# A change to a kernel

A Trainium2 kernel in Tile. Each change is traced through the code before it is run; then its result is given, and at the end why.

## The inputs

From the reference program:

~~~python
D_MODEL = 1024
BATCH = 1
SEQ = 512
DEPTH = 1
N_META = 16
NORM_EPS = 1e-6
SSM_WIDTH = D_MODEL // 2
SSM_GROUP = 16
SSM_GROUPS = SSM_WIDTH // SSM_GROUP
SSM_STATE = 64
ML_WIDTH = D_MODEL
ML_HEADS = 4
ML_HEAD_DIM = ML_WIDTH // ML_HEADS
ML_CHUNK = 64
ML_CONV = 4
ML_QKV_BLOCK = 4
PEER_HEADS = 8
PEER_NKEYS = 128
PEER_EXPERTS = PEER_NKEYS * PEER_NKEYS
PEER_TOPK = 16
PEER_QDIM = 256
PEER_HALF = PEER_QDIM // 2
PEER_TOKEN_BLOCK = 256
IN_COLS = SSM_WIDTH + 2 * ML_WIDTH + 2 * D_MODEL
kernel_name = "hybrid_s5_mlstm_peer_block"
~~~

The reference program's inputs, by name, type and shape:

~~~text
x: float32 [1, 512, 1024]
meta_tokens: float32 [16, 1024]
norm1_g: float32 [1, 1024]
w_in: float32 [1, 1024, 4608]
ssm_a_re: float32 [1, 32, 64]
ssm_a_im: float32 [1, 32, 64]
ssm_log_dt: float32 [1, 32]
ssm_b_re: float32 [1, 32, 64, 16]
ssm_b_im: float32 [1, 32, 64, 16]
ssm_c_re: float32 [1, 32, 16, 64]
ssm_c_im: float32 [1, 32, 16, 64]
ssm_d: float32 [1, 512]
ssm_w_glu: float32 [1, 512, 512]
ssm_b_glu: float32 [1, 512]
w_ssm_out: float32 [1, 512, 1024]
ml_conv_w: float32 [1, 4, 1024]
ml_conv_b: float32 [1, 1024]
ml_wq: float32 [1, 256, 4, 4]
ml_wk: float32 [1, 256, 4, 4]
ml_wv: float32 [1, 256, 4, 4]
ml_w_if: float32 [1, 3072, 8]
ml_b_if: float32 [1, 8]
ml_norm_g: float32 [1, 1024]
ml_skip: float32 [1, 1024]
w_ml_out: float32 [1, 1024, 1024]
w_out: float32 [1, 1024, 1024]
norm2_g: float32 [1, 1024]
peer_w_q: float32 [1, 1024, 2048]
peer_sub_keys: float32 [1, 8, 2, 128, 128]
peer_u: float32 [1, 16384, 1024]
peer_v: float32 [1, 16384, 1024]
final_norm_g: float32 [1024]
~~~

## The kernel

This version passes the check below. Parts that the changes do not touch are left out, as marked.

~~~python
import math
from contextlib import ExitStack
import numpy as np
import concourse.bass as bass
import concourse.tile as tile
from concourse import mybir
from concourse.masks import make_identity
from concourse._compat import with_exitstack
F32 = mybir.dt.float32
F32R = mybir.dt.float32r
BF16 = mybir.dt.bfloat16
I32 = mybir.dt.int32
U32 = mybir.dt.uint32
AF = mybir.ActivationFunctionType
OP = mybir.AluOpType
AX = mybir.AxisListType
PSUM = bass.MemoryType.PSUM
DRAM = bass.MemoryType.DRAM
P = 128
D = 1024
NK = D // P
NM = 16
S = 512
T = NM + S
NT = S // P
EPS = 1e-6
G = 32
NP_ = G // 2
CH = 16
L = 8
NC_ = T // L
NCR = S // L
H = 4
DH = 256
PH = 8
NKEY = 128
TOPK = 16
NSEG = 2 * PH
NEG = -3.0e38
CNT = [TOPK // (a + 1) for a in range(TOPK)]
NCAND = sum(CNT)
PAR = (("a_re", 16), ("a_im", 16), ("log_dt", 16), ("b_re", 256), ("b_im", 256), ("c_re", 256), ("c_im", 256),
       ("b_glu", 4), ("conv_w", 32), ("conv_b", 8), ("w_if", 192), ("mnorm_g", 8), ("skip", 8),
       ("wqkv", 192))
TWO_PI = 2.0 * math.pi
MAGIC = 12582912.0
def f32(ap):
    return ap.bitcast(F32)
@with_exitstack
def tile_hybrid_block(ctx: ExitStack, tc: tile.TileContext, a: dict, out: bass.AP, dbg: dict | None = None):
    nc = tc.nc
    V, A, PE, GP, SY = nc.vector, nc.scalar, nc.tensor, nc.gpsimd, nc.sync
    def dump(name, ap):
        if dbg is not None and name in dbg:
            SY.dma_start(dbg[name], ap)
    cst = ctx.enter_context(tc.tile_pool(name="cst", bufs=1))
    dram = ctx.enter_context(tc.tile_pool(name="dram", bufs=1, space=DRAM))
    ident = cst.tile([P, P], F32, name="ident")
    make_identity(nc, ident)
    def split(hi, lo, src, eng=V):
        A.activation(hi, src, AF.Copy)
        eng.tensor_tensor(lo, src, f32(hi), op=OP.subtract)
    def mm3(ps, lh, ll, rh, rl, first, last):
        PE.matmul(ps, lh, rh, start=first, stop=False)
        PE.matmul(ps, lh, rl, start=False, stop=False)
        return PE.matmul(ps, ll, rh, start=False, stop=last)
    def rsqrt_cols(pool, ms, n, tag):
        e = pool.tile([P, n], F32, name=f"{tag}e", tag=f"{tag}e")
        V.tensor_scalar(e, ms, EPS, None, op0=OP.add)
        s = pool.tile([P, n], F32, name=f"{tag}s", tag=f"{tag}s")
        A.activation(s, e, AF.Sqrt)
        r = pool.tile([P, n], F32, name=f"{tag}r", tag=f"{tag}r")
        V.reciprocal(r, s)
        t = pool.tile([P, n], F32, name=f"{tag}t", tag=f"{tag}t")
        V.tensor_tensor(t, r, r, op=OP.mult)
        V.tensor_tensor(t, t, e, op=OP.mult)
        V.tensor_scalar(t, t, -0.5, 1.5, op0=OP.mult, op1=OP.add)
        o = pool.tile([P, n], F32, name=f"{tag}o", tag=f"{tag}o")
        V.tensor_tensor(o, r, t, op=OP.mult)
        return o
    h2d = dram.tile([S, D], F32, name="h2d")
    x0 = cst.tile([P, D], F32, name="x0")
    xnp = ctx.enter_context(tc.tile_pool(name="xnp", bufs=4))
    xh, xl = front(tc, a, dbg, cst, dram, xnp, ident, h2d, x0, dump, split, mm3, rsqrt_cols)
    peer(tc, a, out, dbg, cst, dram, xh, xl, ident, h2d, x0, dump, split, mm3, rsqrt_cols)
def front(tc, a, dbg, cst, dram, xnp, ident, h2d, x0, dump, split, mm3, rsqrt_cols):
    nc = tc.nc
    V, A, PE, GP, SY = nc.vector, nc.scalar, nc.tensor, nc.gpsimd, nc.sync
    es = ExitStack()
    with es:
        lng = es.enter_context(tc.tile_pool(name="lng", bufs=1))
        wp = es.enter_context(tc.tile_pool(name="wp", bufs=2))
        sm = es.enter_context(tc.tile_pool(name="sm", bufs=1))
        ps = es.enter_context(tc.tile_pool(name="ps", bufs=4, space=PSUM))
        pt = es.enter_context(tc.tile_pool(name="pt", bufs=4, space=PSUM))
        phase = {}
        nblk = [0]
        def half(name, slot, shape=(P, 4, T), dt=F32):
            pool = phase["pool"] if slot[0] == "p" else lng
            return pool.tile(list(shape), dt, tag=slot, name=name)
        def pmm(name, shape=(P, 512)):
            return ps.tile(list(shape), F32, tag="mm", name=name)
        def ptr(name, shape=(P, 512)):
            return pt.tile(list(shape), F32, tag="tr", name=name)
        def quart(name, shape=(P, 2, T), dt=F32):
            return phase["q"].tile(list(shape), dt, tag="q", name=name)
        def wblock(src, name, nk=NK):
            raw = wp.tile([P, NK, P], F32, tag="wraw", name=f"{name}_w", bufs=2)
            SY.dma_start(raw[:, :nk], src)
            hi = wp.tile([P, NK, P], F32R, tag="whi", name=f"{name}_h")
            lo = wp.tile([P, NK, P], F32R, tag="wlo", name=f"{name}_l")
            nblk[0] += 1
            split(hi[:, :nk], lo[:, :nk], raw[:, :nk], GP if nblk[0] % 2 and nblk[0] > 12 else V)
            return hi, lo
        def small(name, shape, src=None, eng=None, dt=F32):
            t = sm.tile(list(shape), dt, name=name)
            if src is not None:
                (eng or GP).dma_start(t, src)
            return t
        def tt(o, x, y, op, eng=V):
            eng.tensor_tensor(o, x, y, op=op)
        p5 = ExitStack()
        g1x = half("g1x", "mix0", (P, 2, D))
        g1 = g1x[:, 0]
        xg = []
        for i in range(0, NT, 2):
            t = half(f"x{i}", f"xct{i // 2}", (P, 2, D))
            for j in range(2):
                (SY, A)[j].dma_start(t[:, j], a["x"][(i + j) * P:(i + j + 1) * P, :])
                xg.append(t[:, j])
        xg.insert(0, g1x[:NM, 1])
        A.dma_start(xg[0], a["meta"])
        A.dma_start(g1, a["g1"].to_broadcast([P, D]))
        par = sm.tile([P, sum(n for _, n in PAR)], F32, name="par")
        SY.dma_start(par, a["par"])
        pv, o = {}, 0
        for nm, n in PAR:
            pv[nm] = par[:, o:o + n]
            o += n
        lam_r, lam_i, ldt, bglu, convb, mng, msk = (pv[n] for n in (
            "a_re", "a_im", "log_dt", "b_glu", "conv_b", "mnorm_g", "skip"))
        b_r, b_i, c_r, c_i = (pv[n].rearrange("p (q c) -> p q c", c=CH) for n in ("b_re", "b_im", "c_re", "c_im"))
        convw = pv["conv_w"].rearrange("p (k j) -> p k j", j=4)
        wqkv = pv["wqkv"].rearrange("p (n k d) -> p n k d", n=6, d=4)
        wif = pv["w_if"].rearrange("p (k g) -> p k g", g=8)
        bif = small("bif", (H, 2), a["b_if"], A)
        phase["pool"] = p5.enter_context(tc.tile_pool(name="p5", bufs=1))
        s5p = half("s5p", "pE", (P, 8, NP_, CH))
        nc_i, bb_r, bb_i, bt = (s5p[:, n] for n in range(4))
        bmask = small("bmask", (P, 32, 4))
        GP.memset(bmask, 1.0)
        GP.affine_select(bmask, bmask, pattern=[[-4, 32], [0, 4]], compare_op=OP.is_ge, fill=0.0, base=0,
                         channel_multiplier=1)
        GP.affine_select(bmask, bmask, pattern=[[4, 32], [0, 4]], compare_op=OP.is_ge, fill=0.0, base=3,
                         channel_multiplier=-1)
        def blockdiag(o, n, b0, nb, eng=GP):
            sh = [P, nb, 32, 4]
            tt(o.rearrange("p b (n d) -> p b n d", d=4), wqkv[:, n, b0:b0 + nb].unsqueeze(2).to_broadcast(sh),
               bmask.unsqueeze(1).to_broadcast(sh), OP.mult, eng)
        wg = small("wg", (P, 16, 36))
        V.memset(wg, 0.0)
        pg = ptr("wgp", (P, 16, 8))
        bdt = []
        for n in range(3):
            if n < 2:
                t2 = half(f"bdt{n}", f"xmt{n}", (P, 2, NK, P))
            t = t2[:, n // 2]
            blockdiag(t, 3 + n, 0, NK)
            bdt.append(t)
        def sp(name, shape=(P, NP_)):
            return sm.tile(list(shape), F32, name=name)
        dts = sp("dts")
        A.activation(dts, ldt, AF.Exp)
        ar, th = sp("ar"), sp("th")
        tt(ar, lam_r, dts, OP.mult)
        tt(th, lam_i, dts, OP.mult)
        mag = sp("mag")
        A.activation(mag, ar, AF.Exp)
        nn = sp("nn")
        V.tensor_scalar(nn, th, 1.0 / TWO_PI, MAGIC, op0=OP.mult, op1=OP.add)
        V.tensor_scalar(nn, nn, MAGIC, None, op0=OP.subtract)
        r = sp("red")
        c1, c2 = 6.28125, float(np.float32(0.0019350051879882812))
        c3 = TWO_PI - c1 - c2
        V.scalar_tensor_tensor(r, nn, -c1, th, op0=OP.mult, op1=OP.add)
        V.scalar_tensor_tensor(r, nn, -c2, r, op0=OP.mult, op1=OP.add)
        V.scalar_tensor_tensor(r, nn, -c3, r, op0=OP.mult, op1=OP.add)
        PI_ = float(np.nextafter(np.float32(math.pi), np.float32(0)))
        V.tensor_scalar(r, r, PI_, -PI_, op0=OP.min, op1=OP.max)
        sn, cs, rab = sp("sn"), sp("cs"), sp("rab")
        A.activation(sn, r, AF.Sin)
        A.activation(rab, r, AF.Abs)
        V.tensor_scalar(rab, rab, -1.0, math.pi / 2, op0=OP.mult, op1=OP.add)
        A.activation(cs, rab, AF.Sin)
        pw_r, pw_i = sp("pw_r", (P, NP_, L + 1)), sp("pw_i", (P, NP_, L + 1))
        V.memset(pw_r[:, :, 0], 1.0)
        V.memset(pw_i[:, :, 0], 0.0)
        tt(pw_r[:, :, 1], mag, cs, OP.mult)
        tt(pw_i[:, :, 1], mag, sn, OP.mult)
        tmp = sp("ptmp", (P, NP_, 4))
        def cmul(o_r, o_i, x_r, x_i, y_r, y_i, t, eng=V):
            tt(o_r, x_r, y_r, OP.mult, eng)
            tt(t, x_i, y_i, OP.mult, eng)
            tt(o_r, o_r, t, OP.subtract, eng)
            tt(o_i, x_r, y_i, OP.mult, eng)
            tt(t, x_i, y_r, OP.mult, eng)
            tt(o_i, o_i, t, OP.add, eng)
        for n in (1, 2, 4):
            sh = [P, NP_, n]
            cmul(pw_r[:, :, n + 1:2 * n + 1], pw_i[:, :, n + 1:2 * n + 1], pw_r[:, :, 1:n + 1], pw_i[:, :, 1:n + 1],
                 pw_r[:, :, n:n + 1].to_broadcast(sh), pw_i[:, :, n:n + 1].to_broadcast(sh), tmp[:, :, :n])
        l2, t1, fr, fi, am1 = sp("l2"), sp("t1"), sp("fr"), sp("fi"), sp("am1")
        tt(l2, lam_r, lam_r, OP.mult)
        tt(t1, lam_i, lam_i, OP.mult)
        tt(l2, l2, t1, OP.add)
        V.reciprocal(l2, l2)
        V.tensor_scalar(am1, pw_r[:, :, 1], -1.0, None, op0=OP.add)
        tt(fr, am1, lam_r, OP.mult)
        tt(t1, pw_i[:, :, 1], lam_i, OP.mult)
        tt(fr, fr, t1, OP.add)
        tt(fr, fr, l2, OP.mult)
        tt(fi, pw_i[:, :, 1], lam_r, OP.mult)
        tt(t1, am1, lam_i, OP.mult)
        tt(fi, fi, t1, OP.subtract)
        tt(fi, fi, l2, OP.mult)
        sh = [P, NP_, CH]
        cmul(bb_r, bb_i, b_r, b_i, fr.unsqueeze(2).to_broadcast(sh), fi.unsqueeze(2).to_broadcast(sh), bt)
        ss = small("ss", (P, NT + 1))
        V.memset(ss, float(D))
        sqt = half("sqt", "mix1", (P, 2, D))
        for i in range(NT + 1):
            n = P if i else NM
            sq = sqt[:, i % 2]
            A.activation(sq[:n], xg[i][:n], AF.Square, scale=1.0 / math.sqrt(D), accum_out=ss[:n, i:i + 1])
        rstd = rsqrt_cols(sm, ss, NT + 1, "n1")
        xnh = [xnp.tile([P, 4, T], F32R, tag="xn", name=f"xnh{j}") for j in range(2)]
        xnl = [xnp.tile([P, 4, T], F32R, tag="xn", name=f"xnl{j}") for j in range(2)]
        for i in range(NT + 1):
            n = P if i else NM
            c0 = NM + (i - 1) * P if i else 0
            V.scalar_tensor_tensor(xg[i][:n], xg[i][:n], rstd[:n, i:i + 1], g1[:n], op0=OP.mult, op1=OP.mult)
            for j in range(2):
                p = ptr(f"xt{i}{j}", (P, 4, P))
                for k in range(4):
                    PE.transpose(p[:, k, :n], xg[i][:n, (4 * j + k) * P:(4 * j + k + 1) * P], ident[:n, :n])
                split(xnh[j][:, :, c0:c0 + n], xnl[j][:, :, c0:c0 + n], p[:, :, :n])
        def proj(hi, lo, ps_, rhs, nk=NK):
            for k in range(nk):
                rh, rl = rhs(k)
                mm3(ps_, hi[:, k], lo[:, k], rh, rl, k == 0, k == nk - 1)
        ut = half("ut", "mix1", (P, 4, L, NC_))
        ud = dram.tile([G * CH, L, NC_], F32, name="ud")
        for b in range(4):
            hi, lo = wblock(a["w_in"][b], f"wu{b}")
            for n0, n1 in ((0, 34), (34, NC_)):
                p = pmm(f"u{b}{n0}", (P, L, n1 - n0))
                proj(hi, lo, p, lambda k: [x[k // 4][:, k % 4, n0 * L:n1 * L].rearrange("p (c t) -> p t c", t=L)
                                           for x in (xnh, xnl)])
                A.copy(ut[:, b, :, n0:n1], p)
            SY.dma_start(ud[b * P:(b + 1) * P], ut[:, b])
        for b in range(NK):
            PE.matmul(pg[:, b], bdt[0][:, b], wif[:, b], start=True, stop=False)
            PE.matmul(pg[:, b], bdt[1][:, b], wif[:, 8 + b], start=False, stop=True)
            PE.matmul(pg[:, 8 + b], bdt[2][:, b], wif[:, 16 + b], start=True, stop=True)
        V.tensor_copy(wg[:, :, 0:4], pg[:, :, 0:4])
        V.tensor_copy(wg[:, :, 32:36], pg[:, :, 4:8])
        V.tensor_scalar(nc_i, c_i, -1.0, None, op0=OP.mult)
        w1 = [half(f"w1{x}", f"pA{x}", (P, NP_, L, CH)) for x in "ri"]
        l3 = [half(f"l3{x}", f"pC{x}", (P, NP_, L, CH)) for x in "ri"]
        sh = [P, NP_, CH]
        for j in range(L):
            e = L - 1 - j
            cmul(w1[0][:, :, j], w1[1][:, :, j], bb_r, bb_i, pw_r[:, :, e].unsqueeze(2).to_broadcast(sh),
                 pw_i[:, :, e].unsqueeze(2).to_broadcast(sh), s5p[:, 4 + j % 2 + 2 * (j >= 5)], V if j < 5 else GP)
        for j in range(L):
            tb2 = s5p[:, 6 + j % 2]
            x_r, x_i = pw_r[:, :, j + 1].unsqueeze(2).to_broadcast(sh), pw_i[:, :, j + 1].unsqueeze(2).to_broadcast(sh)
            tt(l3[0][:, :, j], c_r, x_r, OP.mult, GP)
            tt(tb2, c_i, x_i, OP.mult, GP)
            tt(l3[0][:, :, j], l3[0][:, :, j], tb2, OP.subtract, GP)
            tt(l3[1][:, :, j], c_r, x_i, OP.mult, GP)
            tt(tb2, nc_i, x_r, OP.mult, GP)
            tt(l3[1][:, :, j], tb2, l3[1][:, :, j], OP.subtract, GP)
        xmt = [half(f"xmt{j}", f"xmt{j}") for j in range(2)]
        xct = [half(f"xct{j}", f"xct{j}") for j in range(2)]
        def xmconv(b):
            hi, lo = wblock(a["w_in"][4 + b], f"wx{b}")
            xm, xc = xmt[b // 4][:, b % 4], xct[b // 4][:, b % 4]
            for h in range(2):
                p = pmm(f"xm{b}{h}", (P, T // 2))
                proj(hi, lo, p, lambda k: [x[k // 4][:, k % 4, h * 264:(h + 1) * 264] for x in (xnh, xnl)])
                A.copy(xm[:, h * 264:(h + 1) * 264], p)
            V.tensor_scalar(xc, xm, convw[:, b, 3:4], convb[:, b:b + 1], op0=OP.mult, op1=OP.add)
            for s_ in (1, 2, 3):
                V.scalar_tensor_tensor(xc[:, s_:], xm[:, :T - s_], convw[:, b, 3 - s_:4 - s_], xc[:, s_:],
                                       op0=OP.mult, op1=OP.add)
            sg = half(f"silu{b}", "mix0", (P, T))
            A.activation(sg, xc, AF.Sigmoid)
            tt(xc, xc, sg, OP.mult)
        for b in range(4):
            xmconv(b)
        l1 = [half(f"l1{x}", f"pB{x}", (P, NP_, P)) for x in "ri"]
        for x in range(2):
            for q in range(4):
                p = ptr(f"l1p{x}{q}", (P, 4, P))
                for k in range(4):
                    PE.transpose(p[:, k], w1[x][:, 4 * q + k].rearrange("p l c -> p (l c)"), ident)
                A.copy(l1[x][:, 4 * q:4 * q + 4], p)
        gkd = half("gk", "pF", (P, 4, NP_, 2, CH))
        gk, gd_ = gkd[:, 0], gkd[:, 1]
        GP.memset(gkd[:, 2:], 0.0)
        for g in range(2):
            for x, c_ in enumerate((c_r, nc_i)):
                GP.tensor_copy(gkd[g * 64:(g + 1) * 64, 2 + x, :, g], c_[g * 64:(g + 1) * 64])
        A.dma_start(gd_.rearrange("p q g c -> p (q g c)"), a["ssm_d"].to_broadcast([P, G * CH]))
        for g in range(2):
            GP.affine_select(gd_[:, :, g], gd_[:, :, g], pattern=[[0, NP_], [-1, CH]], compare_op=OP.is_equal, fill=0.0,
                             base=-(L - 1) * CH, channel_multiplier=1)
        ug = half("ug", "mix1", (P, G, NC_))
        for t_ in range(L):
            (SY, A)[t_ % 2].dma_start(ug[t_ * CH:(t_ + 1) * CH], ud[:, t_, :].rearrange("(g c) n -> c g n", c=CH))
        vs = half("vs", "pE", (P, NC_, 2, NP_))
        for x in range(2):
            for q0, q1 in ((0, 7), (7, 14), (14, 16)):
                p = ptr(f"v{x}{q0}", (P, 7, NC_))
                for pr in range(q0, q1):
                    for g in range(2):
                        PE.matmul(p[g * 64:(g + 1) * 64, pr - q0], l1[x][:, pr, g * 64:(g + 1) * 64], ug[:, 2 * pr + g],
                                  start=True, stop=True)
                A.copy(vs[:, :, x, q0:q1].rearrange("p n q -> p q n"), p[:, :q1 - q0])
        gp_ = ptr("gk", (P, NP_, 2, CH))
        for b in range(4, NK):
            for pr in range(4 * (b - 4), 4 * (b - 3)):
                for x in range(2):
                    PE.matmul(gp_[:, pr], w1[x][:, pr].rearrange("p l c -> p (l c)"), gkd[:, 2 + x, pr],
                              start=x == 0, stop=x == 1)
            xmconv(b)
        tt(gk, gp_, gd_, OP.add)
        l2t = [half(f"l2t{j}", f"pD{j}", (P, G // 2, L, CH)) for j in range(2)]
        for j in range(2):
            V.memset(l2t[j], 0.0)
        for t_ in range(L):
            n = CH * (t_ + 1)
            for j in range(2):
                SY.dma_start(l2t[j][0:n, :, t_], gk[P - n:P, 8 * j:8 * j + 8].rearrange("p q g c -> p (q g) c"))
        st = half("st", "pBi", (P, NC_ - 1, 2, NP_))
        a8r = pw_r[:, :, L].unsqueeze(1).to_broadcast([P, 2, NP_])
        a8i = sp("a8i", (P, 2, NP_))
        V.tensor_scalar(a8i[:, 0], pw_i[:, :, L], -1.0, None, op0=OP.mult)
        V.tensor_copy(a8i[:, 1], pw_i[:, :, L])
        V.tensor_copy(st[:, 0], vs[:, 0])
        sc1, sc2 = sp("sc1", (P, 2, NP_)), sp("sc2", (P, 2, NP_))
        for n in range(1, NC_ - 1):
            tt(sc1, a8r, st[:, n - 1], OP.mult)
            tt(sc2[:, 0], a8i[:, 0], st[:, n - 1, 1], OP.mult)
            tt(sc2[:, 1], a8i[:, 1], st[:, n - 1, 0], OP.mult)
            tt(sc1, sc1, vs[:, n], OP.add)
            tt(st[:, n], sc1, sc2, OP.add)
        ys = half("ys", "pBr", (P, G, NCR))
        for q in range(2):
            for par in range(2):
                p = ptr(f"y{q}{par}", (P, 8, NCR))
                s_ = slice(par * 64, (par + 1) * 64)
                for i in range(8):
                    g = 16 * q + 2 * i + par
                    PE.matmul(p[:, i], l2t[g // 16][:, g % 16].rearrange("p l c -> p (l c)"), ug[:, g, 2:],
                              start=True, stop=False)
                    for x in range(2):
                        PE.matmul(p[:, i], l3[x][s_, g // 2].rearrange("p l c -> p (l c)"), st[s_, 1:, x, g // 2],
                                  start=False, stop=x == 1)
                A.copy(ys[:, 16 * q:16 * q + 16].rearrange("p (i r) n -> p r i n", r=2)[:, par], p)
        yd = dram.tile([L, G, CH, NCR], F32, name="yd")
        yt = half("yt", "pAr", (P, 4, L, NCR))
        for t_ in range(L):
            (SY, A)[t_ % 2].dma_start(yd[t_].rearrange("g c n -> c g n"), ys[t_ * CH:(t_ + 1) * CH])
        for t_ in range(L):
            (SY, A)[t_ % 2].dma_start(yt[:, :, t_], yd[t_].rearrange("(q g) c n -> (g c) q n", q=4))
        mix = [half(f"mix{j}", f"mix{j}", (P, 4, S)) for j in range(2)]
        for b in range(NK):
            hi, lo = wblock(a["w_in"][20 + b], f"wgs{b}")
            p = pmm(f"gs{b}")
            proj(hi, lo, p, lambda k: [x[k // 4][:, k % 4, NM:] for x in (xnh, xnl)])
            A.activation(mix[b // 4][:, b % 4], p, AF.Sigmoid)
        dump("ys_pre", yt)
        yg = half("yg", "pCr", (P, 4, S))
        A.activation(yg, yt.rearrange("p q l n -> p q (l n)"), AF.Gelu_apprx_tanh)
# ... lines 387 to 390 left out
        for b in range(4):
            hi, lo = wblock(a["w_glu"][b], f"wglu{b}", 4)
            p = pmm(f"glu{b}")
            proj(hi, lo, p, lambda k: [ygh[:, k], ygl[:, k]], 4)
            sg = half(f"sglu{b}", ("pBr", "pBi")[b % 2], (P, S))
            A.activation(sg, p, AF.Sigmoid, bias=bglu[:, b:b + 1])
            tt(yg[:, b], yg[:, b], sg, OP.mult)
            split(y2h[:, b], y2l[:, b], yg[:, b])
        dump("ys_glu", yg)
        for b in range(NK):
            hi, lo = wblock(a["w_ssm_out"][b], f"wso{b}", 4)
            p = pmm(f"so{b}", (P, L, NCR))
            proj(hi, lo, p, lambda k: [y2h[:, k], y2l[:, k]], 4)
            mv = mix[b // 4][:, b % 4].rearrange("p (n l) -> p l n", l=L)
            tt(mv, p, mv, OP.mult)
        p5.close()
        pm_ = ExitStack()
        phase["pool"] = pm_.enter_context(tc.tile_pool(name="pmh", bufs=2, reuse_waits="tile"))
        phase["q"] = pm_.enter_context(tc.tile_pool(name="pmq", bufs=13, reuse_waits="tile"))
        zs_ = {}
        def zgate(h):
            zs = quart(f"zs{h}", (P, NT, DH))
            for kk in range(2):
                hi, lo = wblock(a["w_in"][12 + 2 * h + kk], f"wz{h}{kk}")
                p = pmm(f"z{h}{kk}")
                proj(hi, lo, p, lambda k: [x[k // 4][:, k % 4, NM:] for x in (xnh, xnl)])
                zt = quart(f"zt{h}{kk}", (P, S))
                A.activation(zt, p, AF.Sigmoid)
                p = ptr(f"zp{h}{kk}", (P, NT, P))
                for i in range(NT):
                    PE.transpose(p[:, i], zt[:, i * P:(i + 1) * P], ident)
                A.copy(zs[:, :, kk * P:(kk + 1) * P], p)
            zs_[h] = zs
        qk_, v_ = {}, {}
        def queries(h):
# ... lines 426 to 429 left out
            for kk in range(2):
                b = 2 * h + kk
                src = xct[b // 4][:, b % 4]
                p = pmm(f"q{h}{kk}")
                PE.matmul(p, bd[:, 0, kk], src[:, NM:], start=True, stop=True)
                A.copy(qt[:, kk, NM:], p)
                p = pmm(f"k{h}{kk}")
                PE.matmul(p, bd[:, 1, kk], src[:, NM:], start=True, stop=True)
                V.tensor_copy(kt[:, kk, NM:], p)
                p = ptr(f"km{h}{kk}", (P, NM))
                PE.matmul(p, bd[:, 1, kk], src[:, :NM], start=True, stop=True)
                V.tensor_copy(kt[:, kk, :NM], p)
            qk_[h] = qt, kt
        def values(h):
# ... lines 444 to 446 left out
            vm = phase["q"].tile([NM, DH + 1], F32, tag="vm", name=f"vm{h}", bufs=H)
            V.memset(vt[:, :, DH:], 1.0)
            V.memset(vm[:, DH:], 1.0)
            for i in range(-1, NT):
                n = P if i >= 0 else NM
                c0 = NM + i * P if i >= 0 else 0
                p = ptr(f"v{h}{i}", (P, DH))
                for kk in range(2):
                    b = 2 * h + kk
                    PE.matmul(p[:n, kk * P:(kk + 1) * P], xmt[b // 4][:, b % 4, c0:c0 + n], bd[:, 0, kk],
                              start=True, stop=True)
                V.tensor_copy(vt[:, i, :DH] if i >= 0 else vm[:, :DH], p[:n])
            v_[h] = vt, vm
        rwa, rwb = half("rwa", "pm", (H, 4, T)), half("rwb", "pm", (H, 4, T))
        li, xf, e_, y_ = (rwa[:, n] for n in range(4))
        y2_, z_, lf = (rwb[:, n] for n in range(3))
        amu = phase["q"].tile([H, T], F32, tag="amu", name="amu", bufs=1)
        for h in range(2):
            c = slice(h * 264, (h + 1) * 264)
            p = ptr(f"gate{h}", (36, 264))
            for k in range(16):
                src = (xct if k < 8 else xmt)[(k % 8) // 4][:, k % 4, c]
                PE.matmul(p, wg[:, k], src, start=k == 0, stop=k == 15)
            A.activation(li[:, c], p[0:H], AF.Identity, bias=bif[:, 0:1])
# ... lines 471 to 474 left out
        queries(0)
        V.tensor_scalar(xf, xf, bif[:, 1:2], None, op0=OP.add)
        A.activation(e_, xf, AF.Abs)
        A.activation(e_, e_, AF.Exp, scale=-1.0)
        V.tensor_scalar(y_, e_, 2.0, None, op0=OP.add)
        V.reciprocal(y_, y_)
        tt(y_, y_, e_, OP.mult)
        tt(y2_, y_, y_, OP.mult)
        V.tensor_scalar(z_, y2_, 1.0 / 15, None, op0=OP.mult)
        for n in (13, 11, 9, 7, 5, 3):
            V.scalar_tensor_tensor(z_, z_, 1.0 / n, y2_, op0=OP.add, op1=OP.mult)
        V.scalar_tensor_tensor(z_, z_, 1.0, y_, op0=OP.add, op1=OP.mult)
        V.tensor_scalar(xf, xf, 0.0, None, op0=OP.min)
        V.scalar_tensor_tensor(lf, z_, -2.0, xf, op0=OP.mult, op1=OP.add)
        rst, fl, mr = e_, y_, y2_
        V.memset(rst, 1.0)
        ST = [0] + [NM + i * P for i in range(NT)] + [T]
        for s0 in ST[:-1]:
            V.memset(rst[:, s0:s0 + 1], 0.0)
        V.tensor_tensor_scan(fl, rst, lf, 0.0, op0=OP.mult, op1=OP.add)
        V.tensor_tensor_scan(mr, lf, li, 0.0, op0=OP.add, op1=OP.max)
# ... lines 496 to 501 left out
        A.activation(em, mr, AF.Exp, scale=-1.0)
# ... lines 503 to 506 left out
        def slot(j, i):
            return i * (i + 1) // 2 + j if j >= 0 else 10 + i
# ... lines 509 to 523 left out
        sel = phase["q"].tile([H, H, P], F32, tag="sel", name="sel", bufs=1)
        GP.memset(sel, 1.0)
        GP.affine_select(sel, sel, pattern=[[-1, H], [0, P]], compare_op=OP.is_equal, fill=0.0, base=0,
                         channel_multiplier=1)
        cmask = small("cmask", (P, P))
        GP.memset(cmask, 0.0)
        GP.affine_select(cmask, cmask, pattern=[[1, P]], compare_op=OP.is_ge, fill=-1.0e30, base=0,
                         channel_multiplier=-1)
        gm = [half(f"gm{j}", f"xmt{j}", (P, 4, S)) for j in range(2)]
        def gmgate(b):
            hi, lo = wblock(a["w_in"][28 + b], f"wgm{b}")
            p = pmm(f"gm{b}")
            proj(hi, lo, p, lambda k: [x[k // 4][:, k % 4, NM:] for x in (xnh, xnl)])
            A.activation(gm[b // 4][:, b % 4], p, AF.Sigmoid)
        OFF = [0, 512, 896, 1152]
        for h in range(H):
# ... lines 540 to 568 left out
            dn = sm.tile([P, NT], F32, tag="dn", name=f"dn{h}", bufs=2)
# ... lines 570 to 579 left out
            hss = sm.tile([P, NT], F32, tag="hss", name=f"hss{h}", bufs=2)
# ... lines 581 to 597 left out
        phase["pool"] = es.enter_context(tc.tile_pool(name="pe", bufs=1, reuse_waits="tile"))
# ... lines 599 to 615 left out
        def wout(c, slots):
            got = []
            for n in range(2):
                th = half(f"woh{c}{n}", slots[2 * n], (P, 4, 512), F32R)
                tl = half(f"wol{c}{n}", slots[2 * n + 1], (P, 4, 512), F32R)
                for m in range(2):
                    raw = wp.tile([P, 2, 512], F32, tag="wraw", name=f"wo{c}{n}{m}", bufs=2)
                    SY.dma_start(raw, a["w_out"][c, 2 * n + m])
                    split(th[:, 2 * m:2 * m + 2], tl[:, 2 * m:2 * m + 2], raw, V)
                got += [(th[:, k], tl[:, k]) for k in range(4)]
            return got
# ... lines 627 to 634 left out
        for c, slots in ((0, ("xct0", "xct1", "mix0", "xmt0")), (1, ("pA0", "pA1", "pB0", "pB1"))):
            wo = wout(c, slots)
            if c == 1:
                g2 = wp.tile([P, D], F32, tag="wraw", name="g2", bufs=2)
                A.dma_start(g2, a["g2"].to_broadcast([P, D]))
                xh = [xnp.tile([P, 4, S], F32R, tag="xn", name=f"x2h{j}") for j in range(2)]
                xl = [xnp.tile([P, 4, S], F32R, tag="xn", name=f"x2l{j}") for j in range(2)]
            for i in range(NT):
# ... lines 643 to 651 left out
                ss = sm.tile([P, 1], F32, tag="ss2", name=f"ss2{i}", bufs=2)
# ... lines 653 to 663 left out
def peer(tc, a, out, dbg, cst, dram, xh, xl, ident, h2d, x0, dump, split, mm3, rsqrt_cols):
    nc = tc.nc
    V, A, PE, GP, SY = nc.vector, nc.scalar, nc.tensor, nc.gpsimd, nc.sync
    NTD = NT - 1
    SD = NTD * P
    TB = 32
    JB = 4
    RA = 6
    NSP = 44
    SP_ = [j for j in range(NKEY) if j * NSP // NKEY != (j - 1) * NSP // NKEY]
    LATER = [j for j in range(NKEY) if j not in SP_]
    PACE = 3
    def tt(o, x, y, op, eng=V):
        eng.tensor_tensor(o, x, y, op=op)
    es = ExitStack()
    with es:
        pool = es.enter_context(tc.tile_pool(name="pp", bufs=1, reuse_waits="tile"))
        up = es.enter_context(tc.tile_pool(name="up", bufs=2, reuse_waits="tile"))
        hps = es.enter_context(tc.tile_pool(name="hps", bufs=2, space=PSUM))
        gd = dram.tile([SD // TB, P, NKEY, TB], F32, name="gd")
        ad = dram.tile([len(SP_), P, SD], F32, name="ad")
        acts = {}
        def load(j, eng):
            raw = up.tile([P, NK, P], F32, tag="uraw", name=f"u{j}", bufs=3)
            SY.dma_start(raw, a["ut"][j])
            hi = up.tile([P, NK, P], F32R, tag="uhi", name=f"uh{j}", bufs=3)
            lo = up.tile([P, NK, P], F32R, tag="ulo", name=f"ul{j}", bufs=3)
            split(hi, lo, raw, eng)
            return hi, lo
        def hidden(j, k0=0, k1=NK, eng=V):
            if k0 == 0:
                acts[j] = *load(j, eng), hps.tile([P, SD], F32, tag="h", name=f"h{j}")
            hi, lo, p = acts[j]
            for k in range(k0, k1):
                mm3(p, hi[:, k], lo[:, k], xh[k // 4][:, k % 4, P:], xl[k // 4][:, k % 4, P:], k == 0, k == NK - 1)
            if k1 == NK:
                acts[j] = up.tile([P, SD], F32, tag="act", name=f"act{j}", bufs=RA + 3)
                A.activation(acts[j], p, AF.Gelu_apprx_tanh)
                if j in SP_:
                    SY.dma_start(ad[SP_.index(j)], acts.pop(j))
        e0 = pool.tile([P, P], I32, name="e0")
        w0 = pool.tile([P, P], F32, name="w0")
        rp = ExitStack()
        rm = rp.enter_context(tc.tile_pool(name="rm", bufs=1, reuse_waits="tile"))
        mp = rp.enter_context(tc.tile_pool(name="mp", bufs=2, space=PSUM))
        rq = ExitStack()
        rw = rq.enter_context(tc.tile_pool(name="rq", bufs=2, reuse_waits="tile"))
        sv = [rm.tile([P, PH, 2, TOPK], F32, name=f"sv{i}") for i in range(NT)]
        si = [rm.tile([P, PH, 2, TOPK], U32, name=f"si{i}") for i in range(NT)]
        iot = rm.tile([P, P], F32, name="iot")
        GP.iota(iot, pattern=[[1, P]], base=0, channel_multiplier=0, allow_small_or_imprecise_dtypes=True)
        def top16(vals, idx, src, tmp):
            V.max(vals[:, 0:8], src)
            V.max_index(idx[:, 0:8], vals[:, 0:8], src)
            V.match_replace(tmp, in_to_replace=vals[:, 0:8], in_values=src, imm_value=NEG)
            V.max(vals[:, 8:16], tmp)
            V.max_index(idx[:, 8:16], vals[:, 8:16], tmp)
        for s_ in range(NSEG):
            raw = rw.tile([P, NK, P], F32, tag="qraw", name=f"wq{s_}")
            SY.dma_start(raw, a["w_q"][s_])
            hi = rw.tile([P, NK, P], F32R, tag="qhi", name=f"wqh{s_}")
            lo = rw.tile([P, NK, P], F32R, tag="qlo", name=f"wql{s_}")
            split(hi, lo, raw)
            p = mp.tile([P, S], F32, tag="mm", name=f"q{s_}")
            for k in range(NK):
                mm3(p, hi[:, k], lo[:, k], xh[k // 4][:, k % 4], xl[k // 4][:, k % 4], k == 0, k == NK - 1)
            qt = rw.tile([P, S], F32, tag="qt", name=f"qt{s_}")
            A.copy(qt, p)
            ky = rw.tile([P, P], F32, tag="ky", name=f"ky{s_}")
            GP.dma_start(ky, a["keys"][:, s_])
            sc = mp.tile([P, NT, P], F32, tag="sc", name=f"sc{s_}")
            for i in range(NT):
                PE.matmul(sc[:, i], qt[:, i * P:(i + 1) * P], ky, start=True, stop=True)
            for i in range(NT):
                tmp = rw.tile([P, P], F32, tag="tk", name=f"tk{s_}{i}")
                top16(sv[i][:, s_ // 2, s_ % 2], si[i][:, s_ // 2, s_ % 2], sc[:, i], tmp)
        rq.close()
        rw = rp.enter_context(tc.tile_pool(name="rw", bufs=2, reuse_waits="tile"))
        prs = {}
        def pairs_of(i, eng=GP):
            sf = rw.tile([P, PH, 2, TOPK], F32, tag="sf", name=f"sf{i}")
            V.tensor_copy(sf, si[i])
            V.tensor_scalar(sf[:, :, 0], sf[:, :, 0], float(NKEY), None, op0=OP.mult)
            cand = rw.tile([P, PH, NCAND], F32, tag="cand", name=f"cand{i}")
            cide = rw.tile([P, PH, NCAND], F32, tag="cide", name=f"cide{i}")
# ... lines 749 to 762 left out
            cs = rw.tile([P, PH, TOPK], F32, tag="cs", name=f"cs{i}")
            ci = rw.tile([P, PH, TOPK], U32, tag="ci", name=f"ci{i}")
            for h in range(PH):
                tmp = rw.tile([P, P], F32, tag="tk", name=f"tkc{i}{h}")
                top16(cs[:, h], ci[:, h], cand[:, h], tmp[:, :NCAND])
                yield
            cf = rw.tile([P, PH, TOPK], F32, tag="cf", name=f"cf{i}")
            V.tensor_copy(cf, ci)
            ef = rw.tile([P, PH, TOPK], F32, tag="ef", name=f"ef{i}")
            eqs = []
            for h in range(PH + 2):
                if h >= 2:
                    V.tensor_reduce(ef[:, h - 2], eqs[h - 2], axis=AX.X, op=OP.add)
                if h < PH:
                    sh = [P, TOPK, NCAND]
                    eq = rw.tile([P, TOPK, NCAND], F32, tag="eq", name=f"eq{i}{h}", bufs=3)
# ... lines 779 to 783 left out
            w = w0.rearrange("p (h k) -> p h k", h=PH) if i == 0 else rw.tile([P, PH, TOPK], F32, tag="gw", name=f"gw{i}")
# ... lines 785 to 787 left out
            sm_ = rw.tile([P, PH], F32, tag="sm_", name=f"sm_{i}")
# ... lines 789 to 792 left out
        def gates(i, beside):
            ef, w = prs[i]
            p = mp.tile([P, 2, P], F32, tag="tr", name=f"et{i}")
            PE.transpose(p[:, 0], ef.rearrange("p h k -> p (h k)"), ident)
            PE.transpose(p[:, 1], w.rearrange("p h k -> p (h k)"), ident)
            ei = rw.tile([P, 2, P], I32, tag="ei", name=f"ei{i}")
            V.tensor_copy(ei[:, 0], p[:, 0])
            wt = rw.tile([P, 3, P], F32, tag="wt", name=f"wt{i}")
# ... lines 801 to 804 left out
            for b in range(P // TB):
                stg = rw.tile([P, NKEY, TB], F32, tag="stg", name=f"stg{i}{b}")
                for q in range(TB // 4):
                    c = slice(b * TB + q * 4, b * TB + q * 4 + 4)
                    sh = [P, 4, P]
                    o1 = rw.tile(sh, F32, tag="o1", name=f"o1{i}{b}{q}", bufs=4)
                    o2 = rw.tile(sh, F32, tag="o2", name=f"o2{i}{b}{q}", bufs=4)
# ... lines 812 to 819 left out
                    p = mp.tile([P, 4, P], F32, tag=("mm", "sc", "tr")[q % 3], name=f"gp{i}{b}{q}")
# ... lines 821 to 826 left out
        def ready(j):
            if j in SP_:
                acts[j] = up.tile([P, SD], F32, tag="act", name=f"acl{j}", bufs=RA + 3)
                SY.dma_start(acts[j], ad[SP_.index(j)])
            else:
                hidden(j)
# ... lines 833 to 835 left out
        def fill(n):
            done[0] += n
            while todo and (len(SP_) * 4 - len(todo)) * whole < done[0] * len(SP_) * 4:
                j, h = todo.pop(0)
                hidden(j, 2 * h, 2 * h + 2, GP)
# ... lines 841 to 851 left out
        vp = es.enter_context(tc.tile_pool(name="vp", bufs=2, reuse_waits="tile"))
        acc = es.enter_context(tc.tile_pool(name="acc", bufs=1, space=PSUM))
        op_ = [acc.tile([P, D], F32, name=f"o{i}") for i in range(NTD)]
        hsl = pool.tile([P, P], F32, name="hsl")
        ac0 = pool.tile([P, D], F32, name="ac0")
        pace = []
        def after(ins, j):
            if j >= 0:
                tc.add_manual_dep(ins.ins, pace[j].ins.name, mybir.DependencyInfo(
                    mybir.DependencyClass.Sync, mybir.DependencyReason.SCHED_ONLY), reason="pace of the gathers")
        def gather(s_):
            g = vp.tile([P, D], F32, tag="gt", name=f"g{s_}", bufs=6)
# ... lines 864 to 866 left out
            if s_ < P:
                jk = vp.tile([P, D], BF16, tag="jk", name=f"jk{s_}", bufs=1)
# ... lines 869 to 877 left out
        for j in range(NKEY):
            if j + RA < NKEY:
                ready(j + RA)
            if j % JB == 0:
                gin = vp.tile([P, SD // TB, JB, TB], F32, tag="gin", name=f"gi{j}")
                SY.dma_start(gin, gd[:, :, j:j + JB].rearrange("b i j t -> i b j t"))
            w = vp.tile([P, SD], F32, tag="w", name=f"w{j}", bufs=3)
            raw = vp.tile([P, D], F32, tag="vraw", name=f"v{j}", bufs=4)
            SY.dma_start(raw, a["v"].rearrange("(i j) d -> i j d", j=NKEY)[:, j])
            vh = vp.tile([P, D], F32R, tag="vhi", name=f"vh{j}", bufs=3)
            vl = vp.tile([P, D], F32R, tag="vlo", name=f"vl{j}", bufs=3)
            split(vh, vl, raw)
            tt(w.rearrange("p (b t) -> p b t", t=TB), gin[:, :, j % JB], acts.pop(j).rearrange("p (b t) -> p b t", t=TB), OP.mult)
            wh = vp.tile([P, SD], F32R, tag="wh", name=f"wh{j}", bufs=3)
            wl = vp.tile([P, SD], F32R, tag="wl", name=f"wl{j}", bufs=3)
# ... lines 893 to 901 left out
        gf = pool.tile([P, D], F32, name="gf")
        SY.dma_start(gf, a["gf"].to_broadcast([P, D]))
        fin = es.enter_context(tc.tile_pool(name="fin", bufs=1, reuse_waits="tile"))
        hr = [fin.tile([P, D], F32, name=f"hr{i}") for i in range(NT)]
        for i in range(NT):
            SY.dma_start(hr[i], h2d[i * P:(i + 1) * P])
        for i in range(NT):
            y = hr[i]
            tt(y, ac0 if i == 0 else op_[i - 1], y, OP.add)
            sq = vp.tile([P, D], F32, tag="vraw", name=f"sq3{i}", bufs=4)
            ss = fin.tile([P, 1], F32, tag="ss3", name=f"ss3{i}", bufs=2)
# ... lines 913 to 919 left out
    def blocks(w):
        k, n = w.shape
        return c(w.reshape(k // P, P, n // P, P).transpose(2, 1, 0, 3))
    def cols(v):
        return c(v.reshape(-1, P).T)
    def pairs(v):
        return c(v.reshape(NP_, 2, 64, -1).transpose(1, 2, 0, 3).reshape(P, NP_, -1))
# ... lines 927 to 957 left out
def kernel(**inputs):
    import concourse.bacc as bacc
    from concourse.bass_utils import run_bass_kernel_spmd
    nc = bacc.Bacc("TRN2", target_bir_lowering=False, num_devices=1)
    arrays = {f"in_{k}": v for k, v in prepare(inputs).items()}
    aps = {k[3:]: nc.dram_tensor(k, v.shape, mybir.dt.from_np(v.dtype), kind="ExternalInput").ap()
           for k, v in arrays.items()}
    out = nc.dram_tensor("out", (S, D), F32, kind="ExternalOutput").ap()
    with tile.TileContext(nc) as tc:
        tile_hybrid_block(tc, aps, out)
    r = run_bass_kernel_spmd(nc, [arrays], core_ids=[0])
    return r.results[0]["out"].reshape(1, S, D)
~~~

## The check

Each version is built for the chip and then run in the instruction-level simulator with its race detector on. The run must end, and the outputs must be finite and agree with the reference within bounds. A version can fail by a data race, a semaphore race, a deadlock, NaN or inf, wrong values, a read of memory that it has not written, or a refusal by the build. The simulator fills memory that was never written with NaN and refuses most reads of bytes that still belong to an earlier tile. Tile gives a tile its slot at its first write; tiles of one tag take their slots in the order in which the code first writes them, while other ready work may be reordered; a deadlock over slots is found when the kernel is built. The race detector takes semaphore waits and drains, with what follows from them, as order. Queue order serves between TensorE's matmuls and transposes, except in the row-tile case below; on another engine it does not order a compute instruction's write after an earlier compute instruction's read, whatever the distance. It also counts as data races, when nothing orders them, two engines on one PSUM bank and 32-partition quadrant, reads included; two matmuls from different row tiles of one tiling mode into one bank and quadrant; and two Pool instructions in which different Q7 cores both read or both write the same 16 partitions, the cores being counted from each operand's start partition. A wait on an engine's compute instruction covers its earlier compute instructions. Most reads of SBUF or PSUM bytes last written under another tensor's name are refused, padding included.

## Change 1, to the kernel above

~~~diff
--- before.py
+++ after.py
@@ -167,6 +167,10 @@
             t = t2[:, n // 2]
             blockdiag(t, 3 + n, 0, NK)
             bdt.append(t)
+        for b in range(NK):
+            PE.matmul(pg[:, b], bdt[0][:, b], wif[:, b], start=True, stop=False)
+            PE.matmul(pg[:, b], bdt[1][:, b], wif[:, 8 + b], start=False, stop=True)
+            PE.matmul(pg[:, 8 + b], bdt[2][:, b], wif[:, 16 + b], start=True, stop=True)
         def sp(name, shape=(P, NP_)):
             return sm.tile(list(shape), F32, name=name)
         dts = sp("dts")
@@ -258,14 +262,30 @@
                                            for x in (xnh, xnl)])
                 A.copy(ut[:, b, :, n0:n1], p)
             SY.dma_start(ud[b * P:(b + 1) * P], ut[:, b])
-        for b in range(NK):
-            PE.matmul(pg[:, b], bdt[0][:, b], wif[:, b], start=True, stop=False)
-            PE.matmul(pg[:, b], bdt[1][:, b], wif[:, 8 + b], start=False, stop=True)
-            PE.matmul(pg[:, 8 + b], bdt[2][:, b], wif[:, 16 + b], start=True, stop=True)
         V.tensor_copy(wg[:, :, 0:4], pg[:, :, 0:4])
         V.tensor_copy(wg[:, :, 32:36], pg[:, :, 4:8])
         V.tensor_scalar(nc_i, c_i, -1.0, None, op0=OP.mult)
-        w1 = [half(f"w1{x}", f"pA{x}", (P, NP_, L, CH)) for x in "ri"]
+        phr, phi = (half(f"ph{x}", f"pA{x}", (P, 2, NP_, NC_)) for x in "ri")
+        phs = (phr[:, 0], phi[:, 0])
+        rho, sct = phr[:, 1], phi[:, 1]
+        V.memset(phs[0][:, :, 0], 1.0)
+        V.memset(phs[1][:, :, 0], 0.0)
+        un = sp("un", (P, 4, NP_))
+        t2 = sp("t2")
+        x_r, x_i = cs, sn
+        for n in range(3):
+            o_r, o_i = (phs[0][:, :, 1], phs[1][:, :, 1]) if n == 2 else (un[:, 2 * n], un[:, 2 * n + 1])
+            cmul(o_r, o_i, x_r, x_i, x_r, x_i, t2)
+            x_r, x_i = o_r, o_i
+        for n in (1, 2, 4, 8, 16, 32):
+            sh = [P, NP_, n]
+            cmul(*(p[:, :, n + 1:2 * n + 1] for p in phs), *(p[:, :, 1:n + 1] for p in phs),
+                 *(p[:, :, n:n + 1].to_broadcast(sh) for p in phs), sct[:, :, :n])
+        m8 = sp("m8")
+        A.activation(m8, ar, AF.Exp, scale=float(L))
+        V.tensor_copy(rho, m8.unsqueeze(2).to_broadcast([P, NP_, NC_]))
+        V.memset(rho[:, :, 0], 0.0)
+        w1 = [half(f"w1{x}", s_, (P, NP_, L, CH)) for x, s_ in (("r", "xct1"), ("i", "xmt1"))]
         l3 = [half(f"l3{x}", f"pC{x}", (P, NP_, L, CH)) for x in "ri"]
         sh = [P, NP_, CH]
         for j in range(L):
@@ -281,9 +301,11 @@
             tt(l3[1][:, :, j], c_r, x_i, OP.mult, GP)
             tt(tb2, nc_i, x_r, OP.mult, GP)
             tt(l3[1][:, :, j], tb2, l3[1][:, :, j], OP.subtract, GP)
-        xmt = [half(f"xmt{j}", f"xmt{j}") for j in range(2)]
-        xct = [half(f"xct{j}", f"xct{j}") for j in range(2)]
+        xmt, xct = [], []
         def xmconv(b):
+            if b % 4 == 0:
+                xmt.append(half(f"xmt{b // 4}", f"xmt{b // 4}"))
+                xct.append(half(f"xct{b // 4}", f"xct{b // 4}"))
             hi, lo = wblock(a["w_in"][4 + b], f"wx{b}")
             xm, xc = xmt[b // 4][:, b % 4], xct[b // 4][:, b % 4]
             for h in range(2):
@@ -297,10 +319,8 @@
             sg = half(f"silu{b}", "mix0", (P, T))
             A.activation(sg, xc, AF.Sigmoid)
             tt(xc, xc, sg, OP.mult)
-        for b in range(4):
-            xmconv(b)
         l1 = [half(f"l1{x}", f"pB{x}", (P, NP_, P)) for x in "ri"]
-        for x in range(2):
+        def l1part(x):
             for q in range(4):
                 p = ptr(f"l1p{x}{q}", (P, 4, P))
                 for k in range(4):
@@ -316,10 +336,27 @@
         for g in range(2):
             GP.affine_select(gd_[:, :, g], gd_[:, :, g], pattern=[[0, NP_], [-1, CH]], compare_op=OP.is_equal, fill=0.0,
                              base=-(L - 1) * CH, channel_multiplier=1)
+        gp_ = ptr("gk", (P, NP_, 2, CH))
+        def gkpart(b):
+            for pr in range(8 * b, 8 * b + 8):
+                for x in range(2):
+                    PE.matmul(gp_[:, pr], w1[x][:, pr].rearrange("p l c -> p (l c)"), gkd[:, 2 + x, pr],
+                              start=x == 0, stop=x == 1)
+        for b in range(4):
+            xmconv(b)
+            (l1part, gkpart)[b // 2](b % 2)
+        tt(gk, gp_, gd_, OP.add)
         ug = half("ug", "mix1", (P, G, NC_))
         for t_ in range(L):
             (SY, A)[t_ % 2].dma_start(ug[t_ * CH:(t_ + 1) * CH], ud[:, t_, :].rearrange("(g c) n -> c g n", c=CH))
-        vs = half("vs", "pE", (P, NC_, 2, NP_))
+        l2t = [half(f"l2t{j}", f"pD{j}", (P, G // 2, L, CH)) for j in range(2)]
+        for j in range(2):
+            V.memset(l2t[j], 0.0)
+        for t_ in range(L):
+            n = CH * (t_ + 1)
+            for j in range(2):
+                SY.dma_start(l2t[j][0:n, :, t_], gk[P - n:P, 8 * j:8 * j + 8].rearrange("p q g c -> p (q g) c"))
+        vs = half("vs", "pE", (P, 2, NP_, NC_))
         for x in range(2):
             for q0, q1 in ((0, 7), (7, 14), (14, 16)):
                 p = ptr(f"v{x}{q0}", (P, 7, NC_))
@@ -327,60 +364,54 @@
                     for g in range(2):
                         PE.matmul(p[g * 64:(g + 1) * 64, pr - q0], l1[x][:, pr, g * 64:(g + 1) * 64], ug[:, 2 * pr + g],
                                   start=True, stop=True)
-                A.copy(vs[:, :, x, q0:q1].rearrange("p n q -> p q n"), p[:, :q1 - q0])
-        gp_ = ptr("gk", (P, NP_, 2, CH))
+                A.copy(vs[:, x, q0:q1], p[:, :q1 - q0])
+        rt = half("rt", "pF", (P, 2, NP_, NC_))
+        sct2 = half("sct2", "pBr", (P, NP_, NC_))
+        def turn(o, v, sg):
+            for x, e_, t in ((0, V, sct), (1, GP, sct2)):
+                tt(o[:, x], v[:, x], phs[0], OP.mult, e_)
+                tt(t, v[:, 1 - x], phs[1], OP.mult, e_)
+                tt(o[:, x], o[:, x], t, OP.add if (x == 0) == (sg < 0) else OP.subtract, e_)
+        turn(rt, vs, -1)
+        for x in range(2):
+            V.tensor_tensor_scan(vs[:, x].rearrange("p q n -> p (q n)"), rho.rearrange("p q n -> p (q n)"),
+                                 rt[:, x].rearrange("p q n -> p (q n)"), 0.0, op0=OP.mult, op1=OP.add)
+        st = half("st", "pBi", (P, 2, NP_, NC_))
+        turn(st, vs, 1)
         for b in range(4, NK):
-            for pr in range(4 * (b - 4), 4 * (b - 3)):
-                for x in range(2):
-                    PE.matmul(gp_[:, pr], w1[x][:, pr].rearrange("p l c -> p (l c)"), gkd[:, 2 + x, pr],
-                              start=x == 0, stop=x == 1)
             xmconv(b)
-        tt(gk, gp_, gd_, OP.add)
-        l2t = [half(f"l2t{j}", f"pD{j}", (P, G // 2, L, CH)) for j in range(2)]
-        for j in range(2):
-            V.memset(l2t[j], 0.0)
-        for t_ in range(L):
-            n = CH * (t_ + 1)
-            for j in range(2):
-                SY.dma_start(l2t[j][0:n, :, t_], gk[P - n:P, 8 * j:8 * j + 8].rearrange("p q g c -> p (q g) c"))
-        st = half("st", "pBi", (P, NC_ - 1, 2, NP_))
-        a8r = pw_r[:, :, L].unsqueeze(1).to_broadcast([P, 2, NP_])
-        a8i = sp("a8i", (P, 2, NP_))
-        V.tensor_scalar(a8i[:, 0], pw_i[:, :, L], -1.0, None, op0=OP.mult)
-        V.tensor_copy(a8i[:, 1], pw_i[:, :, L])
-        V.tensor_copy(st[:, 0], vs[:, 0])
-        sc1, sc2 = sp("sc1", (P, 2, NP_)), sp("sc2", (P, 2, NP_))
-        for n in range(1, NC_ - 1):
-            tt(sc1, a8r, st[:, n - 1], OP.mult)
-            tt(sc2[:, 0], a8i[:, 0], st[:, n - 1, 1], OP.mult)
-            tt(sc2[:, 1], a8i[:, 1], st[:, n - 1, 0], OP.mult)
-            tt(sc1, sc1, vs[:, n], OP.add)
-            tt(st[:, n], sc1, sc2, OP.add)
         ys = half("ys", "pBr", (P, G, NCR))
+        mix = [half("mix0", "mix0", (P, 4, S))]
+        def gsgate(b, beside=None):
+            hi, lo = wblock(a["w_in"][20 + b], f"wgs{b}")
+            p = pmm(f"gs{b}")
+            for k in range(NK):
+                mm3(p, hi[:, k], lo[:, k], xnh[k // 4][:, k % 4, NM:], xnl[k // 4][:, k % 4, NM:], k == 0, k == NK - 1)
+                if beside:
+                    beside(k)
+            A.activation(mix[b // 4][:, b % 4], p, AF.Sigmoid)
         for q in range(2):
             for par in range(2):
-                p = ptr(f"y{q}{par}", (P, 8, NCR))
+                yp = ptr(f"y{q}{par}", (P, 8, NCR))
                 s_ = slice(par * 64, (par + 1) * 64)
-                for i in range(8):
+                def ypart(i):
                     g = 16 * q + 2 * i + par
-                    PE.matmul(p[:, i], l2t[g // 16][:, g % 16].rearrange("p l c -> p (l c)"), ug[:, g, 2:],
+                    PE.matmul(yp[:, i], l2t[g // 16][:, g % 16].rearrange("p l c -> p (l c)"), ug[:, g, 2:],
                               start=True, stop=False)
                     for x in range(2):
-                        PE.matmul(p[:, i], l3[x][s_, g // 2].rearrange("p l c -> p (l c)"), st[s_, 1:, x, g // 2],
+                        PE.matmul(yp[:, i], l3[x][s_, g // 2].rearrange("p l c -> p (l c)"), st[s_, x, g // 2, 1:NC_ - 1],
                                   start=False, stop=x == 1)
-                A.copy(ys[:, 16 * q:16 * q + 16].rearrange("p (i r) n -> p r i n", r=2)[:, par], p)
+                gsgate(2 * q + par, ypart)
+                A.copy(ys[:, 16 * q:16 * q + 16].rearrange("p (i r) n -> p r i n", r=2)[:, par], yp)
         yd = dram.tile([L, G, CH, NCR], F32, name="yd")
         yt = half("yt", "pAr", (P, 4, L, NCR))
         for t_ in range(L):
             (SY, A)[t_ % 2].dma_start(yd[t_].rearrange("g c n -> c g n"), ys[t_ * CH:(t_ + 1) * CH])
         for t_ in range(L):
             (SY, A)[t_ % 2].dma_start(yt[:, :, t_], yd[t_].rearrange("(q g) c n -> (g c) q n", q=4))
-        mix = [half(f"mix{j}", f"mix{j}", (P, 4, S)) for j in range(2)]
-        for b in range(NK):
-            hi, lo = wblock(a["w_in"][20 + b], f"wgs{b}")
-            p = pmm(f"gs{b}")
-            proj(hi, lo, p, lambda k: [x[k // 4][:, k % 4, NM:] for x in (xnh, xnl)])
-            A.activation(mix[b // 4][:, b % 4], p, AF.Sigmoid)
+        mix.append(half("mix1", "mix1", (P, 4, S)))
+        for b in range(4, NK):
+            gsgate(b)
         dump("ys_pre", yt)
         yg = half("yg", "pCr", (P, 4, S))
         A.activation(yg, yt.rearrange("p q l n -> p q (l n)"), AF.Gelu_apprx_tanh)
~~~

### Trace

1. The diff, hunk by hunk.
   - Gate matmuls into `pg` (one "tr" bank) move up to just behind `blockdiag`; their operands are `bdt` (tags xmt0, xmt1) and `wif`.
   - `phr`, `phi` (tags pAr, pAi, shape (P,2,16,66)) are new, viewed as `phs`, `rho`, `sct`. New `sm` tiles are `un`, `t2`, `m8`. `w1` moves to tags xct1 and xmt1.
   - `xmt`, `xct` are allocated inside `xmconv` at b = 0 and b = 4.
   - `l1part`, `gkpart` are interleaved with `xmconv(0..3)`. `gp_`, `gk` and `l2t` move earlier.
   - `vs` becomes (P,2,16,66). `rt` (pF), `sct2` (pBr), `turn` and two `tensor_tensor_scan` calls replace the serial recurrence. `st` (pBi) becomes (P,2,16,66).
   - The sigmoid gates 0..3 interleave with the `y` matmuls (`gsgate`, `ypart`). `mix[1]` is allocated later.

2. Does the early `pg` block the "tr" slots? `pg` takes one of four banks and keeps it until the two `tensor_copy` lines into `wg`. Those copies need only the PE matmuls and the `wg` memset, and neither needs a later "tr" tile. The `xt` tiles are each drained by `split`. No cycle forms. `bdt` is written by GP `blockdiag` before the moved matmuls: n=0 in xmt0[:,0], n=1 in xmt1[:,0], n=2 in xmt1[:,1]. Each column group finishes before the next start in that bank, so a cleared written-bit costs nothing. This closes.

3. `w1` in xct1 and xmt1: the slots are 4*528 = 2112 words and `w1` needs 16*8*16 = 2048. The former tile of xct1 is `x2`, last read by the transposes; that of xmt1 is `bdt1`, last read by the moved matmuls. Both reads come earlier in code. The next tiles, `xmt1` and `xct1`, are first written in `xmconv(4)`, while the last `w1` reads are in `gkpart(1)`, called at b = 3. Slot order is consistent.

4. The interleave: `(l1part, gkpart)[b // 2](b % 2)` gives l1part(0), l1part(1), gkpart(0), gkpart(1). `gkpart` covers pr 0..7 and 8..15, so all 16 are written before `tt(gk, gp_, gd_, OP.add)`. `gp_` is 512 words, one bank, with each start/stop pair adjacent. The operands `gkd[:, 2:]` are filled by GP above the loop. This closes.

5. Space. New maxima: pAr and pAi grow from 8192 to 8448 B, pF from 8192 to 8448, pBi from 8320 to 8448, in all 896 B. `sm` loses `a8i`, `sc1`, `sc2` (384 B) and gains `un`, `t2`, `m8` (256+64+64 = 384 B). Visible total before:
   - `cst` 4608, `xnp` 33792;
   - `lng` 8192+5*8448 = 50432;
   - `wp` 24576;
   - `p5` 8448+16384+16384+16512+8192+16384 = 82304;
   - `sm` about 12300.

   The sum is near 208000 of about 212,800 B, and after the change near 208900. It fits on the printed lines; left-out `sm` tiles cannot be added.

6. The phase table. Base: `x_r, x_i = cs, sn`, squared three times. n=0 fills un[0], un[1]; n=1 fills un[2], un[3]; n=2 fills `phs[..][:, :, 1]`, which is the angle 8*theta. No output aliases its input. This part is right.

7. Which columns of `phs` are written? Column 0 comes from the two memsets and column 1 from the squaring. The loop `for n in (1, 2, 4, 8, 16, 32)` writes `n + 1:2 * n + 1`:
   - n=1 writes 2;
   - n=2 writes 3..4;
   - n=4 writes 5..8;
   - n=16 writes 17..32;
   - n=32 writes 33..64.

   The last column written is 64. The width is NC_ = T // L = 528 // 8 = 66, so columns run 0..65. Does another line write column 65? `V.tensor_copy(rho, ...)` and `V.memset(rho[:, :, 0], 0.0)` touch `phr[:, 1]`, the other half, and `sct` is `phi[:, 1]`. No printed line writes column 65 of either `phs` view.

8. Is column 65 read? `tt(o[:, x], v[:, x], phs[0], OP.mult, e_)` takes the whole (P,16,66) view, and `tt(t, v[:, 1 - x], phs[1], OP.mult, e_)` does the same. `turn(rt, vs, -1)` therefore reads 16 unwritten words per partition in each table, on V and on GP. `phr` and `phi` are the first tiles of pAr and pAi in `p5`, and the pools opened before it stay open, so these bytes are never written rather than left by an earlier tile. The simulator holds NaN there.

9. Does the zero in `rho` contain it? `rt[:, x, q, 65]` is NaN. The flattened scan then reaches n=0 of pair q+1 with state = 0 * NaN + rt = NaN, since a zero factor does not remove NaN. All pairs from q=1 up are spoiled, `st` columns 1..64 feed `ypart`, and the output follows. Even if only the final column were spoiled, which `ypart` skips, the read itself still stands.

10. The remaining places.
    - `vs` is fully written: q ranges 0..7, 7..14, 14..16 with 66 columns.
    - `rho[:, :, 0]` = 0 resets each pair, and the magnitude is exp(8*ar), as wanted.
    - Signs: for sg=-1, x=0 adds v_i*sin and x=1 subtracts v_r*sin, a turn by the negative angle; sg=1 reverses both. These agree.
    - `st[s_, x, g // 2, 1:NC_ - 1]` gives 64 columns, matching NCR and the old states 1..64.
    - `rt` follows `gkd` in pF after the `l2t` DMAs read `gk`; `sct2` follows `l1r` and precedes `ys` in pBr.
    - GP operands in `turn` are all SBUF. V and GP share `phs` and `vs` only as readers before the scans write `vs`, and Tile orders that write.
    - `ypart(k)` runs for k=0..7, once for each of the eight columns of `yp`, in its own bank.

11. Weighing: slots, legality, space and order close on printed lines. One fault remains and is certain on every schedule: `turn` reads column 65 of `phs`, which the doubling loop stops short of. It shows first as a read of never-written memory, with NaN through the scan as its consequence. The forecast is a failure at the first `turn`, named by that read, with NaN as the alternative label for the same fault.

Verdict before the run: it reads memory that it has not written, or goes out of bounds (chance of passing: 3 in 100).

### Result

The version read memory that it had not written, or went out of bounds.

~~~text
RuntimeError: Attempt to read data for sbuf tensor phi_551 (id: 60) accessed memory that's partially uninitialized
~~~

## Trying a fix

Steps 7 and 8 found this. `phi_551` is `phi`, whose half `phs[1]` lacks column 65 of 66, which `turn` reads; `phs[0]` has the same gap. A repair must supply the true power in both tables, so one more clipped doubling round is chosen over a filler.

~~~diff
--- before.py
+++ after.py
@@ -278,8 +278,9 @@
             cmul(o_r, o_i, x_r, x_i, x_r, x_i, t2)
             x_r, x_i = o_r, o_i
-        for n in (1, 2, 4, 8, 16, 32):
-            sh = [P, NP_, n]
-            cmul(*(p[:, :, n + 1:2 * n + 1] for p in phs), *(p[:, :, 1:n + 1] for p in phs),
-                 *(p[:, :, n:n + 1].to_broadcast(sh) for p in phs), sct[:, :, :n])
+        for n in (1, 2, 4, 8, 16, 32, 64):
+            m = min(n, NC_ - 1 - n)
+            sh = [P, NP_, m]
+            cmul(*(p[:, :, n + 1:n + 1 + m] for p in phs), *(p[:, :, 1:m + 1] for p in phs),
+                 *(p[:, :, n:n + 1].to_broadcast(sh) for p in phs), sct[:, :, :m])
         m8 = sp("m8")
         A.activation(m8, ar, AF.Exp, scale=float(L))
~~~

Rounds 1 to 32 keep their ranges; at n = 64, m = 1 and column 65 is column 1 times column 64. Both tables are then whole before `turn` reads them, and no space is added. The six extra small operations read only written columns. What remains is what the first fault hid: rounding of the phase powers, which both turns apply, and the left-out lines. Chance of passing: 80 in 100.

The patched version passed the check.

The run confirms that filling column 65 ends the refusal; the patched version was not run on a chip. The patch cures the fault. "A repair must supply the true power in both tables" is too strong: any value that keeps `rt`, the scan and the second `turn` finite would serve, since `rho` is zero at each pair's first column and `ypart` reads columns 1..64. It adds no ordering of its own and gives up no part of the change. Stopping both turns at column 64 would be another place to mend, with the scan's slices adapted.

## Why change 1 failed

The rule that decides the case, no read of unwritten bytes, comes from the check. Before the change no phase table existed: the serial recurrence made states 0..64 one by one from `pw_r` and `pw_i`, and its loop ended before the last chunk.

On a chip (not run), leftover bytes that keep `rt` and the scan finite would be cut off by the zero in `rho`. NaN or inf would pass through 0 * NaN into later pairs, so harm depends on what those bytes hold.

The trace in hindsight. The forecast was right. Step 7 decided it by comparing the columns written with the width, and step 8 tied the gap to the full-width reads. Step 7's list skips n=8, which writes 9..16 and changes nothing. Step 5 rested partly on left-out lines for the `sm` total. The failing version reached the simulator and the patched version passed, which settles for the check the doubts on space, slots, operand legality and the order in `turn`. The NaN path of step 9 was not run, because the read was refused first. The trace named no second fault, and none showed.

To carry over. When a table is built by doubling, compare the last index written with the table's width, and then with the slice each reader takes. A flattened scan that resets by a zero factor also needs finite values in padding columns.
